# A change to a kernel

A Trainium2 kernel in raw Bass for eight cores. Each change is traced through the code before it is run; then its result is given, and at the end why.

## The inputs

From the reference program:

~~~python
D_MODEL = 2048
BATCH = 1
SEQ = 256
DEPTH = 1
NSA_HEADS = 16
NSA_KV_HEADS = 4
NSA_Q_PER_KV = NSA_HEADS // NSA_KV_HEADS
NSA_HEAD_DIM = 128
CMP_BLOCK = 32
CMP_STRIDE = 16
SLC_BLOCK = 64
SLC_TOP = 16
WINDOW = 512
Q_BLOCK = 128
ROPE_THETA = 500000.0
ROPE_DIM = NSA_HEAD_DIM // 4
SSM_D_INNER = D_MODEL
SSM_HEAD_DIM = 64
SSM_HEADS = SSM_D_INNER // SSM_HEAD_DIM
SSM_GROUPS = 4
SSM_HEADS_PER_GROUP = SSM_HEADS // SSM_GROUPS
SSM_STATE = 128
SSM_CONV = 4
SSM_CHUNK = 128
SSM_CONV_CH = SSM_D_INNER + 2 * SSM_GROUPS * SSM_STATE
PEER_HEADS = 8
PEER_N_KEYS = 128
PEER_N_EXPERTS = PEER_N_KEYS * PEER_N_KEYS
PEER_D_KEY = 256
PEER_TOPK = 16
TOKEN_BLOCK = 128
Q_COLS = NSA_HEADS * NSA_HEAD_DIM
KV_COLS = 3 * 2 * NSA_KV_HEADS * NSA_HEAD_DIM
NSA_GATE_COLS = 3 * NSA_HEADS
Z_COLS = SSM_D_INNER
XBC_COLS = SSM_CONV_CH
DT_COLS = SSM_HEADS
MERGE_COLS = 2 * D_MODEL
IN_SIZES = (Q_COLS, KV_COLS, NSA_GATE_COLS, Z_COLS, XBC_COLS, DT_COLS, MERGE_COLS)
EPS = 1e-6
~~~

The reference program's inputs, by name, type and shape, before any split over the cores:

~~~text
x: float32 [1, 256, 2048]
attn_norm: float32 [1, 2048]
w_in: float32 [1, 2048, 14416]
gate_bias: float32 [1, 2, 2048]
nsa_cmp_pos: float32 [1, 2, 32, 128]
nsa_cmp_w1: float32 [1, 2, 4096, 128]
nsa_cmp_b1: float32 [1, 2, 128]
nsa_cmp_w2: float32 [1, 2, 128, 128]
ssm_conv_w: float32 [1, 4, 3072]
ssm_conv_b: float32 [1, 3072]
ssm_dt_bias: float32 [1, 32]
ssm_a_log: float32 [1, 32]
ssm_d: float32 [1, 32]
ssm_norm: float32 [1, 2048]
w_branch_nsa: float32 [1, 2048, 2048]
w_branch_ssm: float32 [1, 2048, 2048]
w_out: float32 [1, 2048, 2048]
ffn_norm: float32 [1, 2048]
peer_w_q: float32 [1, 2048, 2048]
peer_sub_keys: float32 [1, 8, 2, 128, 128]
peer_u: float32 [1, 16384, 2048]
peer_v: float32 [1, 16384, 2048]
final_norm: float32 [2048]
~~~

## The kernel

This version passes the check below. Parts that the changes do not touch are left out, as marked.

~~~python
from contextlib import ExitStack
import numpy as np
import concourse.bass as bass
from concourse import mybir
from concourse.alu_op_type import AluOpType as ALU
ACT = mybir.ActivationFunctionType
AX = mybir.AxisListType
F32 = mybir.dt.float32
F32R = mybir.dt.float32r
U32 = mybir.dt.uint32
I32 = mybir.dt.int32
I16 = mybir.dt.int16
# ... lines 13 to 15 left out
D = 2048
KT = D // P
S = 256
ST = S // P
OWN = S // CORES
OWN_AT = S - OWN
J = P // OWN
COLS = D // J
EPS = 1e-6
NEG = -1e30
FLOOR = -3.0e38
HEADS, GROUPS, HD = 16, 4, 128
R = HEADS // GROUPS
SCALE = HD ** -0.5
CB, CS = 32, 16
NC = S // CS - CB // CS + 1
GN = GROUPS * NC
ROPE = HD // 4
THETA = 500000.0
SH, SHG, SPD = 32, 8, 64
CONV = 4
X_T, B_T = 16, 4
PH, NKEY, TOPK = 8, 128, 16
PASSES = PH // J
EXPERTS = PASSES * TOPK
PIECE = 2048
# ... lines 42 to 47 stand in the diff
EQUALS = 4
PICKS = 16
PARTS = 3
AFTER_X = 10
C_IDENT, C_ONES, C_TRI, C_SAME, C_IOTA = 0, P, 2 * P, 3 * P, 4 * P
C_END = C_IOTA + 16
T_MASK, T_CB, T_C01, T_TRI, T_QCOS, T_QSIN = 0, S, S + NC, S + 2 * NC, S + 2 * NC + ST * OWN, \
    S + 2 * NC + ST * OWN + ROPE // 2
T_END = T_QSIN + ROPE // 2
V_AN, V_CW, V_CBI, V_B1, V_POS, V_DTB, V_AL, V_D, V_W2 = 0, 16, 112, 136, 138, 202, 234, 266, 298
V_END = V_W2 + 2 * P
GIVEN = (V_END + T_END + 15) // 16 * 16
O_SN, O_FFN, O_FIN = range(3)
def stream_order():
    of = lambda kind, n=KT: [(kind, i) for i in range(n)]
    def spread_over(heavy, light):
        out, taken = [], 0
        for n, piece in enumerate(heavy):
            upto = (n + 1) * len(light) // len(heavy)
            out += [piece] + light[taken:upto]
# ... lines 68 to 86 left out
def core_tables(core):
# ... lines 88 to 97 left out
    for st in range(ST):
# ... lines 99 to 103 left out
    key_table = np.concatenate([np.tile(np.cos(ang), (2, 1)), np.concatenate([-np.sin(ang), np.sin(ang)])], axis=1)
# ... lines 105 to 108 left out
class Steps:
    def __init__(self, eng, sem):
        self.eng, self.sem, self.n = eng, sem, 0
    def mark(self, ins):
        self.n += 1
        ins.then_inc(self.sem, 1)
    def wait(self):
        self.eng.wait_ge(self.sem, self.n)
    def __call__(self, ins):
        self.mark(ins)
# ... lines 119 to 122 left out
def build(nc, a):
    with ExitStack() as ctx:
        def sb(name, n, dt=F32, stack=ctx):
            return stack.enter_context(nc.sbuf_tensor(name + "_sb", [P, n], dt))
        def sem(name):
            return ctx.enter_context(nc.semaphore(name))
        with ExitStack() as as_rounded:
            ring_lo = sb("ring_lo", SLOTS * PIECE, F32R, as_rounded)
            h_hi = sb("h_hi", KT * S, F32R, as_rounded)
            w_hi = sb("w_hi", 2 * PIECE, F32R, as_rounded)
            h_lo = sb("h_lo", KT * S, F32R, as_rounded)
        ring = sb("ring", SLOTS * PIECE)
        late = sb("late", KT * S)
        equal = [sb(f"equal{n}", 2 * PIECE, BF16) for n in range(EQUALS)]
        h_end = sb("h_end", KT * 64)
        tok = sb("tok", ST * D)
        kT = sb("kT", KT * S)
        mT = sb("mT", ST * SH * OWN)
        vtok = sb("vtok", ST * 2 * 512)
        bT = kT[:, 0:B_T * S]
        conv_buf = sb("conv_buf", 2 * S)
        xs_buf = sb("xs_buf", 2 * S)
        c_T = sb("c_T", GROUPS * OWN)
        q_row, z_row, g0_row, g1_row, sq_row = (sb(n, COLS) for n in ("q_row", "z_row", "g0_row", "g1_row", "sq_row"))
        c_pre = q_row[:, 0:S]
        qT = sb("qT", 512)
        oT = qT
        late_rows = late[:, 0:4 * COLS]
        x2_row, h2_row, fT = (late[:, n * COLS:(n + 1) * COLS] for n in (4, 5, 6))
        kc, vc = sb("kc", GN), sb("vc", GROUPS * HD)
        dtT = conv_buf[:, 0:S]
        hid_row, hid = xs_buf[:, 0:P], xs_buf[:, P:P + 2 * GN]
        const, given = sb("const", C_END), sb("given", GIVEN)
        par, table = given[:, 0:V_END], given[:, V_END:V_END + T_END]
        dt_s = sb("dt_s", 64 * 9)
        key_table, blocks = sb("key_table", 2 * S), sb("blocks", P)
        stat = sb("stat", 160)
        own_x = sb("own_x", COLS)
        pick = g0_row
        id_f, id_low, weight = sb("id_f", EXPERTS), sb("id_low", EXPERTS), sb("weight", EXPERTS)
        rest, count = sb("rest", 2 * EXPERTS), sb("count", EXPERTS)
        v_rows = sb("v_rows", EXPERTS, I32)
        parts = sb("parts", PARTS * EXPERTS, BF16)
# ... lines 166 to 172 stand in the diff
        iota16 = const[:, C_IOTA:C_IOTA + 16]
        own_eye = ident[:, P - OWN:P]
        own_tri = table[:, T_TRI:T_TRI + ST * OWN]
        def own_par(k):
            return late_rows[:, k * COLS:(k + 1) * COLS]
        def slot_ap(n, width=PIECE):
            at = (n % SLOTS) * PIECE
            return ring[:, at:at + width]
        bias_rows = {"mg0": g0_row[0:J, :], "mg1": g1_row[0:J, :]}
        norm_rows = late[0:J, 4 * COLS:7 * COLS]
        own_sums = tok[:, 0:SH * OWN]
        placed = [tok[:, 2048:2048 + CB * GN], vtok[:, 0:CB * GN]]
        probs = [tok[:, b * 512:(b + 1) * 512] for b in range(2)]
        probs_T = [tok[:, 1024 + b * 512:1024 + (b + 1) * 512] for b in range(2)]
        cmp_probs, cmp_probs_T = tok[:, 2048:2048 + GN], tok[:, 2112:2112 + GROUPS * P]
        def sq_pair(c):
            return kT[:, c * 1024:c * 1024 + 512]
        def rot_tmp(n):
            return tok[0:ROPE, (n % 2) * 512:(n % 2 + 1) * 512]
        h_rep = kT[:, 0:D]
        top = kT[:, D:2 * D]
        sub_keys = vtok
        ids_diag = [tok[:, s * 2048:(s + 1) * 2048] for s in range(PASSES)]
        ids_all = mT[:, 0:EXPERTS * P // 2].bitcast(I16)
        unread = top.bitcast(BF16)
        landed = [sem(f"landed{k}") for k in range(SLOTS)]
        gathered = [sem(f"gathered{k}") for k in range(SLOTS)]
# ... lines 200 to 202 left out
        v_step, a_step = sem("v_step"), sem("a_step")
        x_in = [sem(f"x_in{c}") for c in range(4)]
        E = {}
        def ev(name):
            if name not in E:
                E[name] = sem(name)
            return E[name]
# ... lines 210 to 212 left out
        def lo_ap(n):
            at = (n % SLOTS) * PIECE
            return ring_lo[:, at:at + PIECE]
        def hi_of(m):
            return w_hi[:, (m % 2) * PIECE:(m % 2 + 1) * PIECE]
# ... lines 218 to 223 left out
        gathers = [("u", e) for e in range(LEAD)]
        for e in range(EXPERTS):
            gathers.append(("v", e))
            if e + LEAD < EXPERTS:
                gathers.append(("u", e + LEAD))
        def pick_ap(e):
            return pick[:, (e % PICKS) * OWN:(e % PICKS + 1) * OWN]
        def share_ap(e):
            return shares[:, (e % 4) * PARTS * OWN:(e % 4 + 1) * PARTS * OWN]
        def sum_ap(e):
            return bank[2 + e // 5][:, (e % 5) * PARTS * OWN:(e % 5 + 1) * PARTS * OWN]
        def gather_no(kind, e):
            return N_STREAM + gathers.index((kind, e))
        def gather_round(n):
            return (n - N_STREAM) // SLOTS + 1
        @block.sync
        def _(sp):
            for c in range(4):
                sp.dma_start(tok[:, c * 1024:(c + 1) * 1024], a["x_T"][c]).then_inc(x_in[c], 16)
            for n, (kind, i) in enumerate(STREAM):
                if n >= SLOTS:
                    sp.wait_ge(piece_used, n - SLOTS + 1)
# ... lines 246 to 253 stand in the diff
                pe.wait_ge(landed[n % SLOTS], 16 * (n // SLOTS + 1))
            def wait_bank_read(o):
                if 2 <= o < FIRST_OUT["b"] + 2:
                    pe.wait_ge(tile_kept, o - 1)
                elif o >= 2:
                    pe.wait_ge(ev("conv"), o - 1 - FIRST_OUT["b"])
            def feature_tile(n, kind, i):
                o, m = out_of(kind, i), HEAVY.index((kind, i))
                hi, lo = hi_of(m), lo_ap(n)
                wait_bank_read(o)
                pe.wait_ge(hi_ready, m + 1)
                for part, (w, x) in enumerate(((hi, h_hi), (hi, h_lo), (lo, h_hi))):
                    if m == 0 and part == 1:
                        pe.wait_ge(ev("h_lo"), 4)
                    if part == 2:
                        pe.wait_ge(lo_ready, m + 1)
                    for k in range(KT):
                        if m == 0 and part == 0 and k % 4 == 0:
                            pe.wait_ge(ev("h_hi"), k // 4 + 1)
# ... lines 273 to 297 left out
            def own_piece(n, kind, i, lhs, per=1):
                b, w, cols = own_bank(kind), slot_ap(n), COLS // per
# ... lines 300 to 328 left out
            def c_piece(n, i):
                b, w = own_bank("c"), slot_ap(n)
# ... lines 331 to 340 left out
            def small_piece(n):
                w = slot_ap(n)
# ... lines 343 to 354 left out
            def w1_piece(n, m):
                w = slot_ap(n)
# ... lines 357 to 464 left out
            def ssm_out():
# ... lines 466 to 468 left out
                for h in range(SHG):
                    for st in range(ST):
                        for g in range(GROUPS):
                            head = g * SHG + h
                            mm = pe.matmul(bank[7][g * OWN:(g + 1) * OWN, h * SPD:(h + 1) * SPD],
                                           mT[:, st * SH * OWN + head * OWN:st * SH * OWN + (head + 1) * OWN],
                                           tok[:, st * D + head * SPD:st * D + (head + 1) * SPD],
# ... lines 476 to 564 left out
            turn_rows(h2_row, bank[4], ev("yn_turned"))
# ... lines 566 to 575 left out
            join_rows(stat[:, 0:1], bank[6], ev("x2_sum"))
            pe.wait_ge(ev("h2_ready"), 1)
            turn_rows(h2_row, bank[4], ev("h2_turned"))
# ... lines 579 to 588 left out
            for s, kind in enumerate(("wqa", "wqb")):
                for i in range(8):
# ... lines 591 to 593 left out
                    if (kind, i) == ("wqa", 3):
                        for j in range(J):
                            rows = slice(j * OWN, (j + 1) * OWN)
                            pe.matmul(bank[(0, 1, 6, 7)[j]][:, :], same[rows, :], h2_row[rows, :], start=True, stop=True)\
# ... lines 598 to 605 left out
                for c in range(2):
                    for j in range(J):
                        at = ((s * J + j) * 2 + c) * NKEY
                        mm = pe.matmul(bank[5][j * OWN:(j + 1) * OWN, c * NKEY:(c + 1) * NKEY],
                                       qT[:, c * P + j * OWN:c * P + (j + 1) * OWN], sub_keys[:, at:at + NKEY],
                                       start=True, stop=True)
                mm.then_inc(ev("key_scores"), 1)
            pe.wait_ge(ev("h_rep_kept"), J)
            for j in range(J):
                for h in range(2):
                    pe.matmul(bank[h][j * OWN:(j + 1) * OWN, 0:S], ident[:, j * OWN:(j + 1) * OWN],
                              x2_row[:, h * S:(h + 1) * S], start=True, stop=False)
            def push(e):
                pe.wait_ge(ev("equal_made"), e - PLAIN + 1)
                pe.wait_ge(ev("shares_made"), e - PLAIN + 1)
                if e >= PLAIN + 4:
                    pe.wait_ge(ev("picked"), e - 3)
                for later in range(e, SHARED):
                    mm = pe.matmul(sum_ap(later), equal[e % EQUALS][:, (later - e) * P:(later - e + 1) * P], share_ap(e),
                                   start=(e == PLAIN and later % 5 == 0), stop=True, skip_group_check=True)
                mm.then_inc(ev("pushed"), 1)
            def add_rows(e):
                n = gather_no("v", e)
                pe.wait_ge(gathered[n % SLOTS], 16 * gather_round(n))
# ... lines 630 to 635 stand in the diff
                mm.then_inc(ev("v_used"), 1)
            add_rows(0)
            spread_ids(1)
            add_rows(1)
            add_rows(2)
            push(PLAIN)
            add_rows(3)
            push(PLAIN + 1)
            add_rows(4)
            push(PLAIN + 2)
            for e in range(PLAIN, EXPERTS - 1):
                if e + 3 < SHARED:
                    push(e + 3)
# ... lines 649 to 655 stand in the diff
                    mm = pe.matmul(bank[q // 2][j * OWN:(j + 1) * OWN, (q % 2) * P:(q % 2 + 1) * P],
                                   pick_ap(e), slot_ap(gather_no("v", e))[:, at:at + P],
                                   start=False, stop=(q % 2 == 1))
                mm.then_inc(ev("quarter_done"), 1)
            def join_half(h):
                pe.wait_ge(ev("x3_sq"), h + 1)
                mm = pe.matmul(bank[6][:, 0:1], same, stat[:, 80 + h:81 + h], start=(h == 0), stop=(h == 1))
                if h == 1:
                    mm.then_inc(ev("x3_sum"), 1)
            pe.wait_ge(ev("picked"), EXPERTS)
            for q in range(QUARTERS):
                last_quarter(q)
            join_half(0)
            join_half(1)
        @block.gpsimd
        def _(pool):
            pool.memset(ones, 1.0).then_inc(ev("shapes_made"), 1)
            pool.wait_ge(ev("shapes_made"), 1)
            pool.affine_select(ident, ones, pattern=[[-1, P]], compare_op=ALU.is_equal, fill=0.0, base=0,
                               channel_multiplier=1).then_inc(ev("shapes_made"), 1)
# ... lines 676 to 679 left out
            pool.wait_ge(ev("sq_ready"), 4)
            pool.dma_start(blocks[0:J, :], a["blocks"]).then_inc(ev("bias_in"), 16)
            for n, kind in enumerate(bias_rows):
                pool.dma_start(bias_rows[kind], a["row_par"][:, n * COLS:(n + 1) * COLS]).then_inc(ev("bias_in"), 16)
            for c in range(4):
                pool.wait_ge(ev("h_ready"), c + 1)
                pool.tensor_copy(h_end[:, c * 256:(c + 1) * 256].rearrange("p (k t) -> p k t", k=4),
                                 tok[:, c * 1024:(c + 1) * 1024].rearrange("p (k t) -> p k t", k=4)[:, :, S - 64:S])\
                    .then_inc(ev("h_end"), 1)
            wait_used(pool, "x", X_T - 1)
            pool.dma_start(norm_rows, a["row_par"][:, 2 * COLS:]).then_inc(ev("norms_in"), 16)
            pool.wait_ge(ev("m_ready"), ST)
            pool.dma_start(sub_keys[:, :], a["sub_keys"]).then_inc(ev("sub_keys_in"), 16)
            for m, (kind, e) in enumerate(gathers):
                n = N_STREAM + m
                if kind == "u" and e % TOPK == 0:
                    pool.wait_ge(ev("expert_ready"), e // TOPK + 1)
                if m < SLOTS:
                    pool.wait_ge(piece_used, n - SLOTS + 1)
# ... lines 699 to 714 stand in the diff
                                            bass.IndirectOffsetOnAxis(ap=v_rows[:, e:e + 1], axis=0),
                                            bounds_check=NKEY * NKEY - 1, oob_is_err=False)\
                        .then_inc(gathered[n % SLOTS], 16)
                else:
                    pool.indirect_dma_start(slot_ap(n), None, a["peer_" + kind],
                                            bass.IndirectOffsetOnAxis(ap=expert[:, e:e + 1], axis=0))\
                        .then_inc(gathered[n % SLOTS], 16)
        @block.scalar
        def _(act):
            st = Steps(act, a_step)
            act.dma_start(given[:, :], a["given"]).then_inc(ev("given_in"), 16)
            def copy(out, x):
                return act.activation(out, x, ACT.Copy)
            def root(src, count):
                act.wait_ge(ev(src), count)
                act.activation(stat[:, 2:3], stat[:, 1:2], ACT.Sqrt).then_inc(ev(src + "_root"), 1)
            for c in range(4):
                act.wait_ge(x_in[c], 16)
                act.activation(kT[:, c * 1024:(c + 1) * 1024], tok[:, c * 1024:(c + 1) * 1024], ACT.Square)\
# ... lines 734 to 736 left out
            act.activation(mT[:, S:2 * S], mT[:, 0:S], ACT.Sqrt).then_inc(ev("x_root"), 1)
            def split_hi(m):
                n = AT[HEAVY[m]]
                act.wait_ge(landed[n % SLOTS], 16 * (n // SLOTS + 1))
                if m >= 2:
                    wait_used(act, *HEAVY[m - 2])
                copy(hi_of(m), slot_ap(n)).then_inc(hi_ready, 1)
# ... lines 744 to 778 left out
            def exp_scores(g):
                act.wait_ge(ev("scored"), g + 1)
                for b in range(2):
                    part = probs[g % 2][:, b * S:(b + 1) * S]
                    act.activation(part, part, ACT.Exp, bias=stat[:, 16 + g * 2 + b:17 + g * 2 + b],
                                   accum_out=stat[:, 32 + g * 2 + b:33 + g * 2 + b]).then_inc(ev("exps"), 1)
# ... lines 785 to 796 left out
            for n, (kind, i) in enumerate(STREAM[:AT["bs", 0]]):
# ... lines 798 to 820 left out
                if (kind, i) == ("slck", 1):
                    act.wait_ge(ev("dt_in"), 1)
                    act.activation(dt_s[:, 192:256], dt_s[:, 128:192], ACT.Exp, scale=-1.0).then_inc(ev("dt_exp"), 1)
# ... lines 824 to 834 left out
                elif (kind, i) == ("wink", 2):
                    act.wait_ge(ev("hid_turned"), 1)
                    for c in range(2):
                        act.activation(hid[:, c * GN:(c + 1) * GN], bank[6][:, c * 64:c * 64 + GN], ACT.Gelu,
                                       bias=par[:, V_B1 + c:V_B1 + c + 1]).then_inc(ev("hid_ready"), 1)
# ... lines 840 to 846 left out
                elif (kind, i) == ("v", 7):
                    act.wait_ge(ev("cmp_scored"), 1)
                    for g in range(GROUPS):
                        part = cmp_probs[:, g * NC:(g + 1) * NC]
                        act.activation(part, part, ACT.Exp, bias=stat[:, 48 + g:49 + g],
                                       accum_out=stat[:, 56 + g:57 + g]).then_inc(ev("cmp_exps"), 1)
# ... lines 853 to 882 left out
            root("y_var", 1)
# ... lines 884 to 888 left out
            root("x2_var", 1)
# ... lines 890 to 900 left out
            for s, kind in enumerate(("wqa", "wqb")):
# ... lines 902 to 907 left out
                if s == 0:
                    act.wait_ge(ev("choice_in"), 1)
                    act.activation(choice_gate[:, 0:TOPK], choice_gate[:, 0:TOPK], ACT.Exp).then_inc(ev("choice_exp"), 1)
                    keep_ids(0)
            def act_of(e):
                act.wait_ge(ev("u_used"), e + 1)
                act.activation(act_row[:, e:e + 1], dot[:, e:e + 1], ACT.Gelu).then_inc(ev("acted"), 1)
            def weight_parts(e):
# ... lines 916 to 918 left out
                act.wait_ge(ev("gates_kept"), e // TOPK + 1)
                st(act.activation(left[0], act_row[:, e:e + 1], ACT.Copy, scale=choice_gate[:, e:e + 1]))
                for n in range(PARTS - 1):
                    st(copy(part(n), left[n]))
                    st(act.activation(left[n + 1], part(n), ACT.Identity, bias=left[n], scale=-1.0))
                copy(part(PARTS - 1), left[PARTS - 1]).then_inc(ev("parts_ready"), 1)
            def count_equal(e):
                act.wait_ge(ev("equal_made"), e - PLAIN + 1)
                n = (SHARED - e) * P
                act.activation(unread[:, 0:n], equal[e % EQUALS][:, 0:n], ACT.Copy, accum_out=count[:, e:e + 1])\
                   .then_inc(ev("counted"), 1)
            def weigh(e):
                act_of(e)
                if PLAIN <= e < SHARED:
                    weight_parts(e)
            for e in range(4):
                weigh(e)
            act.wait_ge(ev("choice_in"), 2)
            act.activation(choice_gate[:, TOPK:2 * TOPK], choice_gate[:, TOPK:2 * TOPK], ACT.Exp)\
               .then_inc(ev("choice_exp"), 1)
            keep_ids(1)
            for e in range(4, PLAIN + 2):
                weigh(e)
# ... lines 942 to 953 stand in the diff
            def inverse_root(var, root, tmp, out):
                st(v.reciprocal(out, root))
                st(v.tensor_tensor(tmp, out, out, ALU.mult))
                st(v.tensor_tensor(tmp, tmp, var, ALU.mult))
                st(v.tensor_scalar(tmp, tmp, -0.5, 1.5, ALU.mult, ALU.add))
                st(v.tensor_tensor(out, out, tmp, ALU.mult))
            def row_rstd(total, n, name):
                v.tensor_scalar(stat[:, 1:2], total, 1.0 / n, EPS, ALU.mult, ALU.add).then_inc(ev(name), 1)
                v.wait_ge(ev(name), 1)
                v.wait_ge(ev(name + "_root"), 1)
                inverse_root(stat[:, 1:2], stat[:, 2:3], stat[:, 3:4], stat[:, 4:5])
            v.memset(hid_row[:, :], 0.0).then_inc(ev("hid_cleared"), 1)
            v.wait_ge(ev("shapes_made"), 2)
            st(v.tensor_reduce(same[:, 0:OWN], ident.rearrange("p (j t) -> p t j", j=J), AX.X, ALU.add))
            v.tensor_copy(same[:, OWN:P].rearrange("p (j t) -> p j t", j=J - 1),
                          same[:, 0:OWN].unsqueeze(1).broadcast_to([P, J - 1, OWN])).then_inc(ev("same_made"), 1)
            for c in range(4):
                v.wait_ge(ev("sq_ready"), c + 1)
                v.tensor_tensor(sq_pair(c), sq_pair(c), kT[:, c * 1024 + 512:(c + 1) * 1024], ALU.add)\
# ... lines 973 to 975 left out
                for k in range(4 * c, 4 * c + 4):
                    st.mark(v.tensor_scalar(tok[:, k * S:(k + 1) * S], tok[:, k * S:(k + 1) * S],
# ... lines 978 to 980 left out
            v.tensor_scalar(mT[:, 0:S], bank[7][:, 0:S], 1.0 / D, EPS, ALU.mult, ALU.add).then_inc(ev("x_var"), 1)
# ... lines 982 to 989 left out
            def split_lo(m):
                n = AT[HEAVY[m]]
                v.wait_ge(hi_ready, m + 1)
                v.tensor_tensor(lo_ap(n), slot_ap(n), hi_of(m).bitcast(F32), ALU.subtract).then_inc(lo_ready, 1)
# ... lines 994 to 1004 left out
            def dt_bias():
                v.wait_ge(ev("dt_turned"), 1)
                st(v.tensor_tensor(by_tile(dt), by_tile(bank[4][:, 0:64]),
                                   par[:, V_DTB:V_DTB + SH].unsqueeze(1).broadcast_to([P, ST, SH]), ALU.add))
                st(v.tensor_scalar(s_, dt, -1.0, None, ALU.mult))
                v.tensor_tensor(mag, dt, s_, ALU.max).then_inc(ev("dt_in"), 1)
            def softplus():
                v.wait_ge(ev("dt_exp"), 2)
                st(v.tensor_scalar(s_, u, 2.0, None, ALU.add))
# ... lines 1014 to 1016 left out
                st(v.tensor_scalar(acc, s2, 1.0 / 17, 1.0 / 15, ALU.mult, ALU.add))
                for k in (13, 11, 9, 7, 5, 3, 1):
                    st(v.tensor_tensor(acc, acc, s2, ALU.mult))
                    st(v.tensor_scalar(acc, acc, 1.0 / k, None, ALU.add))
                st.mark(v.tensor_tensor(acc, acc, s_, ALU.mult))
                st.mark(v.tensor_scalar(dt, dt, 0.0, None, ALU.max))
                st(v.tensor_scalar(neg_a, neg_a, -1.0, None, ALU.mult))
                st(v.scalar_tensor_tensor(dt, acc, 2.0, dt, ALU.mult, ALU.add))
# ... lines 1025 to 1037 left out
            def segments():
                v.wait_ge(ev("own_acs"), 1)
                for t in range(ST):
                    for half in range(2):
                        h0 = half * SH // 2
                        at = t * SH * OWN + half * 512
                        st.mark(v.tensor_tensor(
# ... lines 1045 to 1055 left out
            def rope_k(n):
# ... lines 1057 to 1071 left out
                st.mark(v.tensor_tensor(two(other), two(other), over(key_table[0:ROPE, S:2 * S]), ALU.mult))
                st(v.tensor_tensor(two(k), two(k), over(key_table[0:ROPE, 0:S]), ALU.mult))
                v.tensor_tensor(k, k, other, ALU.add).then_inc(ev("k_roped"), 1)
            def place(c):
# ... lines 1076 to 1082 left out
                for r in range(CB // CS):
                    pos = par[:, V_POS + c * CB + r * CS:V_POS + c * CB + (r + 1) * CS]
                    for g in range(GROUPS):
                        ins = v.tensor_tensor(out[:, r * CS:(r + 1) * CS, g, :], chunks[:, :, g, r:r + NC],
                                              pos.unsqueeze(2).broadcast_to([P, CS, NC]), ALU.add)
                ins.then_inc(ev("placed"), 1)
            def rope_q():
# ... lines 1090 to 1094 left out
                tmp = sq_row[:, 0:4 * R * half].rearrange("p (n r d) -> p n r d", n=4, r=R)
                cos, sin = (table[:, c:c + half].unsqueeze(1).broadcast_to([P, R, half]) for c in (T_QCOS, T_QSIN))
                for n, (x, f) in enumerate(((x1, cos), (x2, sin), (x2, cos), (x1, sin))):
                    st.mark(v.tensor_tensor(tmp[:, n], x, f, ALU.mult))
                st.wait()
                st.mark(v.tensor_tensor(x1, tmp[:, 0], tmp[:, 1], ALU.subtract))
                v.tensor_tensor(x2, tmp[:, 2], tmp[:, 3], ALU.add).then_inc(ev("q_roped"), 1)
# ... lines 1102 to 1106 left out
            def cmp_score():
                v.wait_ge(ev("cmp_scores"), 1)
                c3 = cmp_probs.rearrange("p (g n) -> p g n", g=GROUPS)
                st(v.scalar_tensor_tensor(c3, bank[7][:, 0:GN].rearrange("p (g n) -> p g n", g=GROUPS), SCALE,
                                          table[:, T_CB:T_CB + NC].unsqueeze(1).broadcast_to([P, GROUPS, NC]),
                                          ALU.mult, ALU.add))
                v.tensor_reduce(stat[:, 48:52], c3, AX.X, ALU.max, negate=True).then_inc(ev("cmp_scored"), 1)
            def cmp_prob():
# ... lines 1115 to 1117 left out
                st(v.reciprocal(stat[:, 64:68], stat[:, 56:60]))
                st(v.tensor_tensor(stat[:, 64:68], stat[:, 64:68],
                                   gate[:, 0:12].rearrange("p (g b) -> p b g", b=3)[:, 0], ALU.mult))
                st(v.tensor_tensor(c3, c3, table[:, T_C01:T_C01 + NC].unsqueeze(1).broadcast_to([P, GROUPS, NC]), ALU.mult))
                v.tensor_tensor(c3, c3, stat[:, 64:68].unsqueeze(2).broadcast_to([P, GROUPS, NC]), ALU.mult)\
                 .then_inc(ev("cmp_probs"), 1)
            def score(g):
# ... lines 1125 to 1128 left out
                st(v.scalar_tensor_tensor(p3, bank[4 + g % 2][:, :].rearrange("p (b s) -> p b s", b=2), SCALE,
                                          table[:, T_MASK:T_MASK + S].unsqueeze(1).broadcast_to([P, 2, S]),
                                          ALU.mult, ALU.add))
                v.tensor_reduce(stat[:, 16 + 2 * g:18 + 2 * g], p3, AX.X, ALU.max, negate=True).then_inc(ev("scored"), 1)
            def prob(g):
                v.wait_ge(ev("exps"), 2 * g + 2)
                w = stat[:, 72 + 2 * g:74 + 2 * g]
                st(v.reciprocal(w, stat[:, 32 + 2 * g:34 + 2 * g]))
# ... lines 1137 to 1139 left out
            def conv(tile, n, o):
# ... lines 1141 to 1147 left out
                st(v.tensor_scalar(out, u[:, 0:S], w(CONV - 1), par[:, V_CBI + tile:V_CBI + tile + 1], ALU.mult, ALU.add))
                for back in range(1, CONV):
                    ins = v.scalar_tensor_tensor(out[:, back:S], u[:, 0:S - back], w(CONV - 1 - back), out[:, back:S],
                                                 ALU.mult, ALU.add)
# ... lines 1152 to 1154 left out
            def conv_c():
                v.wait_ge(ev("c_turned"), 1)
                for g in range(GROUPS):
# ... lines 1158 to 1160 left out
                    st(v.tensor_scalar(out, bank[4][:, at:at + OWN], w(CONV - 1), par[:, V_CBI + tile:V_CBI + tile + 1],
                                       ALU.mult, ALU.add))
                    for back in range(1, CONV):
                        st(v.scalar_tensor_tensor(out, bank[4][:, at - back:at - back + OWN], w(CONV - 1 - back), out,
                                                  ALU.mult, ALU.add))
                v.nop().then_inc(ev("c_conv"), 1)
                v.nop().then_inc(ev("c_conv_in"), 1)
            def mixing():
# ... lines 1169 to 1176 left out
                st.mark(v.tensor_tensor(heads(skip, 0), own_eye.unsqueeze(1).broadcast_to([P, SH, OWN]),
                                        par[:, V_D:V_D + SH].unsqueeze(2).broadcast_to([P, SH, OWN]), ALU.mult))
                for t in range(ST):
                    m = mT[:, t * SH * OWN:(t + 1) * SH * OWN].rearrange("p (g h t) -> p g h t", g=GROUPS, h=SHG)
                    ins = v.tensor_tensor(m, m, cb[:, t * P:(t + 1) * P].rearrange("p (g t) -> p g t", g=GROUPS)
# ... lines 1182 to 1186 left out
                last = mT[:, (ST - 1) * SH * OWN:ST * SH * OWN]
                v.tensor_tensor(last, last, skip, ALU.add).then_inc(ev("m_ready"), 1)
# ... lines 1189 to 1246 left out
            st(v.tensor_tensor_reduce(out=sq_row[:, :], in0=z_row[:, :], in1=z_row[:, :], scale=1.0, scalar=0.0,
                                      op0=ALU.mult, op1=ALU.add, accum_out=stat[:, 0:1]))
            row_rstd(stat[:, 0:1], COLS, "y_var")
            v.wait_ge(ev("norm_kept"), 3)
            v.scalar_tensor_tensor(h2_row, z_row[:, :], stat[:, 4:5], own_par(O_SN), ALU.mult, ALU.mult)\
# ... lines 1252 to 1256 left out
            v.tensor_tensor(g1_row[:, :], g1_row[:, :], g0_row[:, :], ALU.add).then_inc(ev("merged"), 1)
            wait_product(v, "wo")
            v.wait_ge(ev("own_x_kept"), 1)
            v.tensor_tensor(x2_row, own_bank("wo")[:, :], own_x[:, :], ALU.add).then_inc(ev("x2_ready"), 1)
            v.wait_ge(ev("x2_ready"), 1)
            v.tensor_tensor_reduce(out=sq_row[:, :], in0=x2_row, in1=x2_row, scale=1.0, scalar=0.0,
                                   op0=ALU.mult, op1=ALU.add, accum_out=stat[:, 0:1]).then_inc(ev("x2_sq"), 1)
            v.wait_ge(ev("x2_sum"), 1)
            row_rstd(bank[6][:, 0:1], D, "x2_var")
            v.scalar_tensor_tensor(h2_row, x2_row, stat[:, 4:5], own_par(O_FFN), ALU.mult, ALU.mult)\
# ... lines 1267 to 1272 left out
            paf, pbf = top[:, 1696:1712], top[:, 1712:1728]
            key0, key1, total = top[:, 1728:1744], top[:, 1744:1760], top[:, 1760:1761]
            mat = lambda x: x.rearrange("p (k a) -> p k a", k=TOPK)
            rows = lambda x: x.unsqueeze(2).broadcast_to([P, TOPK, TOPK])
            cols = lambda x: x.unsqueeze(1).broadcast_to([P, TOPK, TOPK])
            def best_keys(s):
# ... lines 1279 to 1284 left out
                for x, y, val, at in halves:
                    st.mark(v.max(val[:, 0:8], x))
                st.wait()
                v.nop(nofuse=True)
                for x, y, val, at in halves:
                    st.mark(v.max_index(at[:, 0:8], val[:, 0:8], x))
                    st.mark(v.match_replace(y, val[:, 0:8], x, FLOOR))
                st.wait()
                v.nop(nofuse=True)
                for x, y, val, at in halves:
                    st.mark(v.max(val[:, 8:16], y))
                st.wait()
                v.nop(nofuse=True)
                for x, y, val, at in halves:
                    st.mark(v.max_index(at[:, 8:16], val[:, 8:16], y))
                st.wait()
                v.nop(nofuse=True)
            def best_pairs():
                st.apart(v.tensor_tensor(mat(cand), rows(sv[:, 0:16]), cols(sv[:, 16:32]), ALU.add))
                st.mark(v.tensor_copy(sif, si))
                st.apart(v.max(best[:, 0:8], cand))
                st.mark(v.max_index(pos[:, 0:8], best[:, 0:8], cand))
                st.apart(v.match_replace(cand2, best[:, 0:8], cand, FLOOR))
                st.apart(v.max(best[:, 8:16], cand2))
                st(v.max_index(pos[:, 8:16], best[:, 8:16], cand2))
                st.mark(v.tensor_scalar(pa, pos, 4, None, ALU.logical_shift_right))
                st(v.tensor_scalar(pb, pos, 15, None, ALU.bitwise_and))
                st.mark(v.tensor_copy(paf, pa))
                st(v.tensor_copy(pbf, pb))
            def experts_of(s):
                both = ((paf, eq, key0), (pbf, eq2, key1))
                for place_, e, _ in both:
                    st.mark(v.tensor_tensor(mat(e), rows(place_), cols(iota16), ALU.is_equal))
                st.wait()
                for c, (_, e, _) in enumerate(both):
                    st.mark(v.tensor_tensor(mat(e), mat(e), cols(sif[:, c * 16:(c + 1) * 16]), ALU.mult))
                st.wait()
                for _, e, key in both:
                    st.mark(v.tensor_reduce(key, mat(e), AX.X, ALU.add))
                st.wait()
                v.scalar_tensor_tensor(expert[:, s * TOPK:(s + 1) * TOPK], key0, float(NKEY), key1, ALU.mult, ALU.add)\
                 .then_inc(ev("expert_ready"), 1)
                st(v.scalar_tensor_tensor(id_f[:, s * TOPK:(s + 1) * TOPK], key0, float(NKEY), key1, ALU.mult, ALU.add))
# ... lines 1328 to 1333 stand in the diff
                g = choice_gate[:, s * TOPK:(s + 1) * TOPK]
                v.tensor_scalar(g, best, best[:, 0:1], None, ALU.subtract).then_inc(ev("choice_in"), 1)
                v.wait_ge(ev("choice_exp"), s + 1)
                st(v.tensor_reduce(total, g, AX.X, ALU.add))
                st(v.reciprocal(total, total))
                v.tensor_scalar(g, g, total, None, ALU.mult).then_inc(ev("gates_kept"), 1)
                v.wait_ge(ev("gates_kept"), s + 1)
            def diag_of_ids(s):
                ids = id_f[:, s * TOPK:(s + 1) * TOPK]
                st.mark(v.tensor_scalar(id_low[:, s * TOPK:(s + 1) * TOPK], ids, float(NKEY * NKEY), None, ALU.subtract))
                v.tensor_tensor(ids_diag[s].rearrange("p (k q) -> p k q", k=TOPK),
                                ident.unsqueeze(1).broadcast_to([P, TOPK, P]), ids.unsqueeze(2).broadcast_to([P, TOPK, P]),
                                ALU.mult).then_inc(ev("ids_diag"), 1)
            def compare(e):
                if e == PLAIN:
                    v.wait_ge(ev("ids_kept"), 4 * PASSES)
                if e >= PLAIN + EQUALS:
                    v.wait_ge(ev("pushed"), e - PLAIN - EQUALS + 1)
                    v.wait_ge(ev("counted"), e - PLAIN - EQUALS + 1)
                n = (SHARED - e) * P
# ... lines 1354 to 1356 left out
            def row_or_none(e):
                v.wait_ge(ev("counted"), e - PLAIN + 1)
                v.scalar_tensor_tensor(v_rows[:, e:e + 1], count[:, e:e + 1], float(NKEY * NKEY), id_low[:, e:e + 1],
                                       ALU.mult, ALU.add).then_inc(ev("v_rows_ready"), 1)
# ... lines 1361 to 1368 left out
            def pick_sum(e):
                v.wait_ge(ev("pushed"), min(e + 4, SHARED) - PLAIN)
                v.wait_ge(ev("counted"), e - PLAIN + 1)
                if e >= PICKS:
                    v.wait_ge(ev("v_used"), e - PICKS + 1)
                st(v.tensor_reduce(pick_ap(e), sum_ap(e).rearrange("p (n t) -> p t n", n=PARTS), AX.X, ALU.add))
                v.scalar_tensor_tensor(pick_ap(e), count[:, e:e + 1].broadcast_to([P, OWN]), 1.0, pick_ap(e),
                                       ALU.is_equal, ALU.mult).then_inc(ev("picked"), 1)
            def choose(s):
                best_keys(s)
                best_pairs()
                experts_of(s)
            def u_dot(e):
                n = gather_no("u", e)
                v.wait_ge(gathered[n % SLOTS], 16 * gather_round(n))
                v.tensor_tensor_reduce(out=slot_ap(n), in0=slot_ap(n), in1=h_rep, scale=1.0, scalar=0.0,
                                       op0=ALU.mult, op1=ALU.add, accum_out=dot[:, e:e + 1]).then_inc(ev("u_used"), 1)
            def pick_own(e):
                v.wait_ge(ev("acted"), e + 1)
                if e >= PICKS:
                    v.wait_ge(ev("v_used"), e - PICKS + 1)
# ... lines 1390 to 1395 stand in the diff
            u_dot(0)
            u_dot(1)
            pick_own(0)
            best_keys(1)
            u_dot(2)
            pick_own(1)
            best_pairs()
            u_dot(3)
            pick_own(2)
            experts_of(1)
            diag_of_ids(1)
            u_dot(4)
            pick_own(3)
            u_dot(5)
            pick_own(4)
            u_dot(6)
            for e in range(PLAIN, SHARED):
                compare(e)
                u_dot(e + 2)
                share_out(e)
                row_or_none(e)
                if e >= PLAIN + 4:
                    pick_sum(e - 4)
            for e in range(SHARED - 4, SHARED):
                pick_sum(e)
            for e in range(SHARED, EXPERTS):
                pick_own(e)
            for h in range(2):
                v.wait_ge(ev("x3_sq"), h + 1)
# ... lines 1425 to 1438 stand in the diff
    return w.reshape(KT // per, per, P, -1).transpose(0, 2, 1, 3).reshape(KT // per, P, -1)
def columns(x):
    return x.reshape(-1, P).T
def spread(x):
    return np.broadcast_to(x, (P, x.shape[-1]))
def lay_out(x, attn_norm, w_in, gate_bias, nsa_cmp_pos, nsa_cmp_w1, nsa_cmp_b1, nsa_cmp_w2, ssm_conv_w, ssm_conv_b,
            ssm_dt_bias, ssm_a_log, ssm_d, ssm_norm, w_branch_nsa, w_branch_ssm, w_out, ffn_norm, peer_w_q,
            peer_sub_keys, peer_u, peer_v, final_norm):
    at = np.cumsum([0, HEADS * HD, 6 * GROUPS * HD, 3 * HEADS, D, (X_T + 2 * B_T) * P, SH, 2 * D])
    q, kv, gates, z, xbc, dt, merge = (w_in[0][:, at[n]:at[n + 1]] for n in range(7))
    branch = lambda b, c: kv[:, (b * 2 + c) * GROUPS * HD:(b * 2 + c + 1) * GROUPS * HD]
    gates = gates.reshape(D, GROUPS, R, 3).transpose(0, 2, 1, 3).reshape(D, 3 * HEADS)
    cw = ssm_conv_w[0].reshape(CONV, X_T + 2 * B_T, P)
    par = np.concatenate([
        columns(attn_norm[0]), cw.transpose(2, 1, 0).reshape(P, -1), columns(ssm_conv_b[0]), nsa_cmp_b1[0].T,
        nsa_cmp_pos[0].transpose(2, 0, 1).reshape(P, 2 * CB), spread(ssm_dt_bias[0]), spread(ssm_a_log[0]),
        spread(ssm_d[0]), nsa_cmp_w2[0].transpose(1, 0, 2).reshape(P, 2 * P)], axis=1)
    assert par.shape[1] == V_END
    shared = {
        "small": row_tiles(np.concatenate([dt, gates], axis=1), KT),
# ... lines 1459 to 1461 left out
        "w1": nsa_cmp_w1[0].reshape(2, 4, 8, P, P).transpose(1, 3, 2, 0, 4).reshape(4, P, PIECE),
        "x": feature_tiles(xbc[:, 0:X_T * P]), "b": feature_tiles(xbc[:, X_T * P:(X_T + B_T) * P]),
        "c": row_tiles(xbc[:, (X_T + B_T) * P:], 4),
        "q": row_tiles(q, 1), "z": row_tiles(z, 1), "mg0": row_tiles(merge[:, 0:D], 1), "mg1": row_tiles(merge[:, D:], 1),
        "bn": row_tiles(w_branch_nsa[0], 1), "bs": row_tiles(w_branch_ssm[0], 1), "wo": row_tiles(w_out[0], 1),
        "wqa": row_tiles(peer_w_q[0][:, 0:D // 2], 2), "wqb": row_tiles(peer_w_q[0][:, D // 2:], 2),
        "peer_u": peer_u[0],
        "peer_v": peer_v[0].reshape(-1, J, QUARTERS, P).transpose(0, 2, 1, 3).reshape(-1, D),
        "sub_keys": peer_sub_keys[0].transpose(3, 0, 1, 2).reshape(P, 2 * PH * NKEY),
        "blocks": (np.arange(J)[:, None] == np.arange(P)[None, :] // OWN).astype(np.float32),
        "row_par": np.concatenate([p.reshape(J, COLS) for p in (gate_bias[0, 0], gate_bias[0, 1], ssm_norm[0], ffn_norm[0],
                                                                final_norm)], axis=1),
# ... lines 1474 to 1476 left out
    for core in range(CORES):
        table, key_table = core_tables(core)
        seen = np.concatenate([np.zeros((OWN_AT - core * OWN, D), np.float32), x[0][:(core + 1) * OWN]])
        each.append({"x": np.ascontiguousarray(seen.T.reshape(4, KT // 4, P, S).transpose(0, 2, 1, 3).reshape(4, P, KT // 4 * S)),
                     "given": np.pad(np.concatenate([par, table], axis=1), ((0, 0), (0, GIVEN - V_END - T_END))),
# ... lines 1482 to 1484 left out
def kernel(**inputs):
# ... lines 1486 to 1491 left out
    a.update({n: d[n] for n in ("given", "peer_u", "peer_v", "sub_keys", "row_par", "key_table", "blocks")})
# ... lines 1493 to 1496 left out
    out = [r.results[c]["out"].reshape(J, OWN, COLS).transpose(1, 0, 2).reshape(OWN, D) for c in range(CORES)]
    return np.ascontiguousarray(np.concatenate(out))[None]
~~~

## The check

Each version is built for the chip and then run in the instruction-level simulator with its race detector on. The run must end, and the outputs must be finite and agree with the reference within bounds. A version can fail by a data race, a semaphore race, a deadlock, NaN or inf, wrong values, a read of memory that it has not written, or a refusal by the build. The simulator fills memory that was never written with NaN and refuses most reads of bytes that still belong to an earlier tile.

## Change 1, to the kernel above

~~~diff
--- before.py
+++ after.py
@@ -42,6 +42,7 @@
 SLOTS = 9
 SMALL = SH + 3 * HEADS
 QUARTERS, QUARTER = 4, 512
+HALF = PIECE // 2
 SHARED = EXPERTS - 2
 PLAIN = 5
 LEAD = 8
@@ -166,7 +167,7 @@
         shares = sb("shares", 4 * PARTS * OWN, BF16)
         tri_short = sb("tri_short", P, BF16)
         gate = sb("gate", 64)
-        expert, last_rows = sb("expert", EXPERTS, I32), sb("last_rows", QUARTERS, I32)
+        expert, last_rows = sb("expert", EXPERTS, I32), sb("last_rows", QUARTERS + 2, I32)
         dot, act_row, choice_gate = sb("dot", EXPERTS), sb("act_row", EXPERTS), sb("choice_gate", EXPERTS)
         bank = [ctx.enter_context(nc.psum_tensor(f"bank{i}", [P, 512], F32)) for i in range(8)]
         ident, ones, tri, same = (const[:, c:c + P] for c in (C_IDENT, C_ONES, C_TRI, C_SAME))
@@ -246,8 +247,8 @@
                 width = KT * SMALL if kind == "small" else PIECE
                 sp.dma_start(slot_ap(n, width), a[kind][i]).then_inc(landed[n % SLOTS], 16)
             sp.wait_ge(ev("out_ready"), 1)
-            sp.dma_start(a["out"], h2_row).then_inc(ev("stored"), 16)
-            sp.wait_ge(ev("stored"), 16)
+            sp.dma_start(a["out"][:, 0:S], h2_row[:, 0:S]).then_inc(ev("stored"), 16)
+            sp.wait_ge(ev("stored"), 32)
         @block.tensor
         def _(pe):
             def use_piece(n):
@@ -630,6 +631,8 @@
                 pe.wait_ge(ev("picked"), e + 1)
                 by_block = slot_ap(n).rearrange("p (h q j c) -> p h j q c", h=2, q=2, j=J)
                 for h in range(2):
+                    if (e, h) == (EXPERTS - 2, 1):
+                        pe.wait_ge(gathered[(n + 1) % SLOTS], 16 * gather_round(n + 1))
                     for j in range(J):
                         mm = pe.matmul(bank[h][j * OWN:(j + 1) * OWN, 0:S].rearrange("p (q c) -> p q c", q=2),
                                        pick_ap(e), by_block[:, h, j], start=False, stop=False)
@@ -649,7 +652,7 @@
                 add_rows(e)
             def last_quarter(q):
                 e = EXPERTS - 1
-                n = gather_no("v", e) + q
+                n = gather_no("v", e) + 1 + q
                 pe.wait_ge(gathered[n % SLOTS], 16 * gather_round(n))
                 for j in range(J):
                     at = q * QUARTER + j * P
@@ -699,16 +702,25 @@
                 else:
                     last_kind, last = gathers[m - SLOTS]
                     pool.wait_ge(ev("u_used" if last_kind == "u" else "v_used"), last + 1)
-                if (kind, e) == ("v", EXPERTS - 1):
+                if (kind, e) == ("v", EXPERTS - 2):
+                    pool.wait_ge(ev("last_rows_ready"), 1)
+                    for h in range(2):
+                        if h > 0:
+                            last_kind, last = gathers[m + h - SLOTS]
+                            pool.wait_ge(ev("u_used" if last_kind == "u" else "v_used"), last + 1)
+                        pool.indirect_dma_start(slot_ap(n)[:, h * HALF:(h + 1) * HALF], None,
+                                                a["peer_v"].rearrange("e (h c) -> (e h) c", h=2),
+                                                bass.IndirectOffsetOnAxis(ap=last_rows[:, QUARTERS + h:QUARTERS + h + 1], axis=0))\
+                            .then_inc(gathered[(n + h) % SLOTS], 16)
+                elif (kind, e) == ("v", EXPERTS - 1):
                     pool.wait_ge(ev("last_rows_ready"), 1)
                     for q in range(QUARTERS):
-                        if q > 0:
-                            last_kind, last = gathers[m + q - SLOTS]
-                            pool.wait_ge(ev("u_used" if last_kind == "u" else "v_used"), last + 1)
+                        last_kind, last = gathers[m + 1 + q - SLOTS]
+                        pool.wait_ge(ev("u_used" if last_kind == "u" else "v_used"), last + 1)
                         pool.indirect_dma_start(slot_ap(n)[:, q * QUARTER:(q + 1) * QUARTER], None,
                                                 a["peer_v"].rearrange("e (q c) -> (e q) c", q=QUARTERS),
                                                 bass.IndirectOffsetOnAxis(ap=last_rows[:, q:q + 1], axis=0))\
-                            .then_inc(gathered[(n + q) % SLOTS], 16)
+                            .then_inc(gathered[(n + 1 + q) % SLOTS], 16)
                 elif kind == "v" and PLAIN <= e < SHARED:
                     pool.wait_ge(ev("v_rows_ready"), e - PLAIN + 1)
                     pool.indirect_dma_start(slot_ap(n), None, a["peer_v"],
@@ -942,12 +954,16 @@
             for e in range(PLAIN, SHARED):
                 count_equal(e)
                 weigh(e + 2)
+            act.wait_ge(ev("eps_made"), 1)
             act.activation(stat[:, 5:6], ones[:, 0:1], ACT.Sqrt)
             for h in range(2):
                 act.wait_ge(ev("quarter_done"), 2 * h + 2)
                 act.activation(sq_row[:, h * S:(h + 1) * S], bank[h][:, 0:S], ACT.Square,
                                accum_out=stat[:, 80 + h:81 + h]).then_inc(ev("x3_sq"), 1)
-            root("x3_var", 1)
+            act.wait_ge(ev("x3_sum"), 1)
+            act.activation(stat[:, 2:3], bank[6][:, 0:1], ACT.Sqrt, bias=stat[:, 6:7], scale=1.0 / D).then_inc(ev("x3_root"), 1)
+            act.wait_ge(ev("out_ready"), 2)
+            act.dma_start(a["out"][:, S:2 * S], h2_row[:, S:2 * S]).then_inc(ev("stored"), 16)
         @block.vector
         def _(v):
             st = Steps(v, v_step)
@@ -1328,6 +1344,10 @@
                 if s == PASSES - 1:
                     st(v.scalar_tensor_tensor(total, key0[:, TOPK - 1:TOPK], float(NKEY), key1[:, TOPK - 1:TOPK],
                                               ALU.mult, ALU.add))
+                    st(v.scalar_tensor_tensor(pbf[:, 0:1], key0[:, TOPK - 2:TOPK - 1], float(NKEY),
+                                              key1[:, TOPK - 2:TOPK - 1], ALU.mult, ALU.add))
+                    for h in range(2):
+                        v.tensor_scalar(last_rows[:, QUARTERS + h:QUARTERS + h + 1], pbf[:, 0:1], 2.0, float(h), ALU.mult, ALU.add)
                     for q in range(QUARTERS):
                         ins = v.tensor_scalar(last_rows[:, q:q + 1], total, float(QUARTERS), float(q), ALU.mult, ALU.add)
                     ins.then_inc(ev("last_rows_ready"), 1)
@@ -1390,6 +1410,7 @@
                 v.tensor_scalar(pick_ap(e), same[:, 0:OWN], act_row[:, e:e + 1],
                                 choice_gate[:, e:e + 1], ALU.mult, ALU.mult).then_inc(ev("picked"), 1)
             st.mark(v.tensor_copy(tri_short[:, :], tri))
+            v.memset(stat[:, 6:7], EPS).then_inc(ev("eps_made"), 1)
             choose(0)
             diag_of_ids(0)
             v.wait_ge(ev("h_rep_kept"), J)
@@ -1425,14 +1446,15 @@
                 st.mark(v.tensor_tensor(x2_row[:, h * S:(h + 1) * S], bank[h][:, 0:S], own_par(O_FIN)[:, h * S:(h + 1) * S],
                                         ALU.mult))
             v.wait_ge(ev("x3_sum"), 1)
-            v.tensor_scalar(stat[:, 1:2], bank[6][:, 0:1], 1.0 / D, EPS, ALU.mult, ALU.add).then_inc(ev("x3_var"), 1)
-            v.wait_ge(ev("x3_var"), 1)
-            v.wait_ge(ev("x3_var_root"), 1)
+            v.wait_ge(ev("x3_root"), 1)
+            st.mark(v.tensor_scalar(stat[:, 1:2], bank[6][:, 0:1], 1.0 / D, EPS, ALU.mult, ALU.add))
             var, y, tmp = stat[:, 1:2], stat[:, 4:5], stat[:, 3:4]
             st(v.reciprocal(y, stat[:, 2:3]))
             st(v.scalar_tensor_tensor(tmp, y, var, y, ALU.mult, ALU.mult))
             st(v.tensor_scalar(tmp, tmp, -0.5, 1.5, ALU.mult, ALU.add))
-            v.tensor_scalar(h2_row, x2_row, y, tmp, ALU.mult, ALU.mult).then_inc(ev("out_ready"), 1)
+            for h in range(2):
+                v.tensor_scalar(h2_row[:, h * S:(h + 1) * S], x2_row[:, h * S:(h + 1) * S], y, tmp, ALU.mult, ALU.mult)\
+                 .then_inc(ev("out_ready"), 1)
 def feature_tiles(w):
     return w.reshape(KT, P, -1, P).transpose(2, 1, 0, 3).reshape(-1, P, KT * P)
 def row_tiles(w, per):
~~~

### Trace

1. The hunks in order.
   - Constants: `HALF` = 1024.
   - `last_rows` grows from 4 to 6 I32 columns.
   - sync: the store covers columns 0..255 of `h2_row`; the wait on `stored` becomes 32.
   - `add_rows`: for (e, h) = (30, 1), an extra wait on `gathered[(n + 1) % SLOTS]`.
   - `last_quarter`: its semaphore index moves up by one.
   - gpsimd: v30 is gathered as two halves, and v31's quarters signal one slot later.
   - scalar: waits on `eps_made`; takes the root straight from `bank[6]` with bias `stat[:, 6:7]`; issues the second half store.
   - vector, `experts_of`: writes `pbf[:, 0:1]` and two new `last_rows` columns.
   - vector: a memset of `stat[:, 6:7]`.
   - vector tail: `x3_var` goes, `x3_root` comes, and the output is written in two halves.

2. Constants. OWN = 32, J = 4, COLS = 512, PASSES = 2, EXPERTS = 32, SHARED = 30, SLOTS = 9, LEAD = 8. In `gathers`, u0..u7 take m = 0..7. For e < 24, v e sits at 8 + 2e and u(e+8) at 9 + 2e. So u30 is m = 53, v23 is 54, u31 is 55, v24 to v31 are 56 to 63. v30 is m = 62 and v31 is m = 63, the last.

3. SBUF space. With the rounded tensors aliasing the later ones, ring + late + equal = 73728 + 16384 + 32768 = 122880 bytes. That equals the rounded stack of 73728 + 3 × 16384.
   - h_end 4096, tok 16384, kT 16384, mT 8192, vtok 8192 bring it to 176128.
   - conv and xs 4096, c_T 512, five rows 10240, qT 2048, kc 240, vc 2048 bring it to 195312.
   - const 2112, given 3776, dt_s 2304, key_table 2048, blocks 512, stat 640, own_x 2048 bring it to 208752.
   - The small tensors add 2896, giving 211648.

   The Trainium skill's SBUF page gives about 208 KiB = 212992 usable bytes. Eight more bytes fit.

4. Do the shifted semaphores keep their counts? `gather_round(n)` is m // 9 + 1.
   - m = 62: previous holders of that semaphore are m = 8, 17, ..., 53, six increments. The first half of v30 makes seven, and the round is 62 // 9 + 1 = 7, so 112.
   - m = 63: holders 0, 9, ..., 54 are seven. The second half makes eight; the PE waits 16 × 8 = 128.
   - m = 64..67, the quarters: 64 // 9 + 1 = 8 for all. Earlier holders 55, 56, 57, 58 each end a seventh increment; the quarter is the eighth.

   v31 no longer increments the m = 63 semaphore, and nobody waits there for v31, because `last_quarter` now uses `gather_no("v", e) + 1 + q`. Producer and consumer agree.

5. Could one of these increments meet an earlier wait? It is enough that each reused semaphore's last waiter is finished.
   - v30 half 0 waits, by the generic branch with `gathers[53]` = u30, for `u_used` >= 31.
   - Half 1 waits with `gathers[54]` = v23 for `v_used` >= 24.
   - v31 waits generically on v23 again, then with `gathers[55..58]` on u31, v24, v25, v26: `u_used` >= 32, then `v_used` >= 25, 26, 27.

   Each of those marks follows the corresponding `gathered` wait on its consumer's own queue. No semaphore receives two gathers in flight, which is what the DMA page warns about. Closed.

6. Is slot memory safe? Both halves of v30 land in the slot of m = 62, last touched by `u_dot(30)`, whose in-place result ends with `u_used` 31. The halves are disjoint, 0..1023 and 1024..2047. v31 lands in the slot of m = 63, last read by `add_rows(23)`, ordered by `v_used` 24. Closed.

7. Does the PE read only landed bytes? `by_block` is "p (h q j c)" with h = 2, q = 2, j = 4, c = 128, so each h covers 1024 columns, exactly `HALF`. h = 0 follows `gathered[n % SLOTS]` at 112; h = 1 follows the added wait at 128. `peer_v` rows are laid out quarter, j, column, so half h of a row holds quarters 2h and 2h + 1. The rearranged row index 2·id + h picks that half.

8. Can the new waits form a cycle? Pool's last waits need v26 consumed. `add_rows(26)` needs its gather, issued earlier by Pool, and `picked` 27 from Vector. Vector's `pick_sum(26)` needs pushes and `v_used` 11. None needs v30 or v31. `add_rows(30)` needs v30's two halves and `picked` 31, and both halves are issued before Pool turns to v31. No cycle.

9. Are the row numbers right? Expert 30 is pass 1, index 14; the code takes `key0[:, TOPK - 2:TOPK - 1]`, index 14. The product 128·key0 + key1 goes to `pbf[:, 0:1]`, F32 in `top` at column 1712. Was `pbf` still needed? Its last reader is the `is_equal` pair in `experts_of`, followed by `st.wait()`, and `best_pairs` does not run again. The call form `st(...)` guards the read by `tensor_scalar`, as it does for `total`. Values reach 2 × 16383 + 1 = 32767, exact.

10. Do the two new columns reach Pool? They are issued before the four quarter columns, and `last_rows_ready` is attached to the last of these. The Trainium skill calls VectorE's queue strict FIFO, so the final instruction's completion comes after theirs. Pool waits for it before v30. Is `unread` able to overwrite `pbf`? Its largest use is (30 − 5) × 128 bf16 = 1600 words, below 1712.

11. The scalar root. `stat[:, 6:7]` is set by the memset carrying `eps_made`, and ACT waits for that before using it as bias. No printed line other than these touches column 6; the left-out lines cannot be tested. The Sqrt reads `bank[6][:, 0:1]` after `x3_sum`, with sqrt(sum/D + EPS), the same quantity as before. The ACT page allows an immediate scale and a per-partition bias, and PSUM input.

12. Is there a bank 6 collision between ACT and Vector reads? The PSUM page says even two reads collide. Vector now waits `x3_root`, carried by that Sqrt, before its own read of `bank[6]`. PE's last write there carries `x3_sum`. The accesses are serial.

13. Vector tail. `st.mark` on var, then `st(v.reciprocal(...))`, whose wait covers both counts, then the product that reads `var`. Correct. `tmp` is waited before the two output halves.

14. Output. First half done makes `out_ready` 1, and SP stores columns 0..255; at 2, ACT stores 256..511. Vector's second write is disjoint from SP's read, and the DRAM column ranges are disjoint. Can SP's `stored` >= 32 pass early? Two DMAs each give 16, so 32 needs every increment of both. ACT waits on `x3_sum` only after its two `x3_sq` marks, so PE's `join_half` can proceed. No hang.

15. Semaphores: `eps_made` and `x3_root` arrive, `x3_var` and `x3_var_root` leave, net zero. The indirect halves use the same form as the quarters, with a `[P, 1]` I32 offset.

16. Weighing. No fault was found. The riskiest access is PE's read of v30's second half under a semaphore belonging to the next slot number; `pe.wait_ge(gathered[(n + 1) % SLOTS], 16 * gather_round(n + 1))` closes it at 128. Residual doubt lies in unseen uses of `stat` column 6 and in one semaphore raised from two DMA queues. The forecast is a pass.

Verdict before the run: it passes the check (chance of passing: 88 in 100).

### Result

The version passed the check. It also gave the right result on a Trainium2 chip.

## Why change 1 passed

A near version failed with a data race:

~~~text
PsumBankConflict: PSUM bank conflict (core 0): Activation READ(bank6) and the earlier DVE READ(bank6) both use PSUM bank 6, partitions 0-31, and nothing orders them: the earlier instruction is DVE instruction #621 and engine Activation is only synchronized with DVE instructions through #618.
[cut]
~~~

From that version to this one:

~~~diff
--- before.py
+++ after.py
@@ -1447,6 +1447,6 @@
                                         ALU.mult))
             v.wait_ge(ev("x3_sum"), 1)
-            st(v.tensor_scalar(stat[:, 1:2], bank[6][:, 0:1], 1.0 / D, EPS, ALU.mult, ALU.add))
             v.wait_ge(ev("x3_root"), 1)
+            st.mark(v.tensor_scalar(stat[:, 1:2], bank[6][:, 0:1], 1.0 / D, EPS, ALU.mult, ALU.add))
             var, y, tmp = stat[:, 1:2], stat[:, 4:5], stat[:, 3:4]
             st(v.reciprocal(y, stat[:, 2:3]))
~~~

The easiest place to break is PSUM bank 6, which two engines now read in the tail. Before the change only Vector read `bank[6][:, 0:1]` there, and the scalar engine's `root("x3_var", 1)` took its input from `stat`. The change makes the scalar engine take its Sqrt straight from `bank[6][:, 0:1]`, while Vector still reads the same column to form `var`. Both engines wait for `x3_sum`, which orders each read after the PE's last write but not against the other read.

The line that orders them is `v.wait_ge(ev("x3_root"), 1)`, placed before Vector's `st.mark(v.tensor_scalar(stat[:, 1:2], bank[6][:, 0:1], ...))`. `x3_root` is carried by that Sqrt, so Vector starts its read after the Sqrt has completed.

In the near version Vector read first, right after `x3_sum`, and waited for `x3_root` only afterwards. Its message names `Activation READ(bank6)` and DVE instruction #621, with Activation synchronized only through #618; #621 is that `tensor_scalar`: it is the third Vector compute instruction after the last `pick_own`, whose `picked` is the last Vector mark that reaches the scalar engine, through the PE, and moving this read behind `x3_root` removed the fault. The rule comes from the Trainium skill's PSUM page and the message: two engines may not access one bank and quadrant at once, two reads included. The moved read may use `st.mark`, since the next `st(v.reciprocal(...))` is counted after it.

The trace in hindsight. Step 12 decided it: it asked whether two reads of bank 6 can collide and closed the question with the `x3_root` wait, the very order the near version lacked. Step 16 names another access as the riskiest, PE's read of v30's second half; the near run points to bank 6 instead.

Steps 9 and 13 rest on `st(...)` waiting, and the rest of `__call__` is left out. Step 10 infers completion order from a strict FIFO queue. Step 11 could not test `stat` column 6 in left-out lines.

The pass shows no fault from column 6 or from `stored` being raised by two DMA queues in the check; the correct chip run agrees but does not prove every schedule.

To carry over. When a change lets a second engine read a PSUM bank directly, check that a semaphore orders the two engines' accesses to that bank and quadrant, even if both only read and both waited for the same producer.
